# A change to a kernel

A Trainium2 kernel in raw Bass. Each change is traced through the code before it is run; then its result is given, and at the end why.

## The inputs

From the reference program:

~~~python
D_MODEL = 1024
BATCH = 1
SEQ = 512
DEPTH = 2
CHUNK = 64
N_MIXERS = 2
N_A = (DEPTH + 1) // 2
N_B = DEPTH // 2
FOX_HEADS = 16
FOX_HEAD_DIM = D_MODEL // FOX_HEADS
Q_BLOCK = 128
RNN_WIDTH = (4 * D_MODEL // 3) // 128 * 128
RNN_BLOCKS = 16
RNN_BLOCK_W = RNN_WIDTH // RNN_BLOCKS
CONV_WIDTH = 4
RG_C = 8.0
D_FF = (8 * D_MODEL // 3 + 255) // 256 * 256
RMS_EPS = 1e-6
kernel_name = "fox_rglru_macaron_hybrid"
_drawn_inputs = setup_inputs
def setup_inputs(seed: int = 0) -> dict:
    key = jax.random.key(seed)
    ks = jax.random.split(key, 24)
    D, R = D_MODEL, RNN_WIDTH
    a0 = jax.random.uniform(ks[20], (N_B, R), jnp.float32, 0.9, 0.999)
    s0 = a0 ** (1.0 / RG_C)
    return {
        "x": jax.random.normal(ks[0], (BATCH, SEQ, D), jnp.float32),
        "ffn1_norm": _gain(ks[1], (DEPTH, D)),
        "ffn1_w_gu": _normal(ks[2], (DEPTH, D, 2 * D_FF), D),
        "ffn1_w_down": _normal(ks[3], (DEPTH, D_FF, D), D_FF),
        "mix_norm": _gain(ks[4], (DEPTH, D)),
        "ffn2_norm": _gain(ks[5], (DEPTH, D)),
        "ffn2_w_gu": _normal(ks[6], (DEPTH, D, 2 * D_FF), D),
        "ffn2_w_down": _normal(ks[7], (DEPTH, D_FF, D), D_FF),
        "fox_w_in": _normal(ks[8], (N_A, D, 3 * D + FOX_HEADS), D),
        "fox_b_f": 2.0 + 0.5 * jax.random.normal(ks[9], (N_A, FOX_HEADS), jnp.float32),
        "fox_w_out": _normal(ks[10], (N_A, D, D), D),
        "lru_w_in": _normal(ks[11], (N_B, D, 2 * R), D),
        "lru_conv_w": _normal(ks[12], (N_B, CONV_WIDTH, R), CONV_WIDTH),
        "lru_conv_b": 0.02 * jax.random.normal(ks[13], (N_B, R), jnp.float32),
        "lru_w_a": _normal(ks[14], (N_B, RNN_BLOCKS, RNN_BLOCK_W, RNN_BLOCK_W), RNN_BLOCK_W),
        "lru_b_a": 0.02 * jax.random.normal(ks[15], (N_B, R), jnp.float32),
        "lru_w_i": _normal(ks[16], (N_B, RNN_BLOCKS, RNN_BLOCK_W, RNN_BLOCK_W), RNN_BLOCK_W),
        "lru_b_i": 0.02 * jax.random.normal(ks[17], (N_B, R), jnp.float32),
        "lru_lambda": jnp.log(s0) - jnp.log1p(-s0),
        "lru_w_out": _normal(ks[18], (N_B, R, D), R),
        "final_norm": _gain(ks[19], (D,)),
    }
def setup_inputs(seed=0):
    import zlib
    import numpy as np
    out = dict(_drawn_inputs(seed))
    spreads = {}
    factors = {'lru_b_a': 34.257, 'lru_b_i': 21.804}
    for name, (base, spread) in spreads.items():
        noise = np.random.default_rng([zlib.crc32(name.encode()), seed]).standard_normal(out[name].shape)
        drawn = base * np.exp(spread * noise) if base else spread * noise
        out[name] = __import__('jax').numpy.asarray(drawn.astype(out[name].dtype))
    for name, factor in factors.items():
        out[name] = (out[name] * factor).astype(out[name].dtype)
    return out
~~~

## The kernel

This version passes the check below. Parts that the changes do not touch are left out, as marked.

~~~python
from contextlib import ExitStack
import numpy as np
import concourse.bass as bass
from concourse import mybir
F32 = mybir.dt.float32
F32R = mybir.dt.float32r
ALU = mybir.AluOpType
ACT = mybir.ActivationFunctionType
AX = mybir.AxisListType
ts = bass.ts
P = 128
T = 512
D = 1024
DEPTH = 2
HEADS = 16
HEAD_DIM = D // HEADS
R = (4 * D // 3) // 128 * 128
LRU_BLOCKS = 16
LRU_BLOCK = R // LRU_BLOCKS
TAPS = 4
RG_C = 8.0
D_FF = (8 * D // 3 + 255) // 256 * 256
EPS = 1e-6
KD = D // P
KF = D_FF // P
KR = R // P
TT = T // P
# ... lines 28 to 38 left out
COL_CONV_W = COL_GAIN + N_NORMS * KD
COL_CONV_B = COL_CONV_W + TAPS * KR
COL_B_A = COL_CONV_B + KR
COL_B_I = COL_B_A + KR
# ... lines 43 to 56 left out
BASE, COLS, UNIT_COLS = {}, {}, []
for _kind, _n, _cols in STREAM:
    BASE[_kind], COLS[_kind] = len(UNIT_COLS), _cols
# ... lines 60 to 66 left out
FREED = {"gu0": 0, "qk": KF, "gu1": KF + KD, "gu2": 2 * KF + KD, "gu3": 3 * KF + KD}
def build_trunk(nc, x_t, params, gu, down, qk, f_w, v_w, fox_out, rec, gates, gate_br, lru_out, out_t):
    ctx = ExitStack()
    with ctx:
        base = (nc.sbuf_base + 31) // 32 * 32
        nc_room = nc.sbuf_bytes_remaining
        ctx.enter_context(nc.sbuf_tensor("slab", [P, (nc.sbuf_bytes_remaining - 64) // 4], F32))
        end = [0]
        def place(at, name, cols, dt=F32, parts=P):
            return nc.alloc_sbuf_tensor_at(name, [parts, cols], dt, offset=base + 4 * at)
        def area(cols):
            at = end[0]
            end[0] = at + (cols + 7) // 8 * 8
            return at
        def sb(name, cols, dt=F32, parts=P):
            return place(area(cols), name, cols, dt, parts)
        def sem(name):
            return ctx.enter_context(nc.semaphore(name))
# ... lines 85 to 91 left out
        sq_at = area(2 * T)
        sq = place(sq_at, "sq", 2 * T)
        ones = sb("ones", P)
        ident = sb("ident", P)
        ident_r = sb("ident_r", P, F32R)
        mask_r = sb("mask_r", P, F32R)
        eps = sb("eps", 1)
        r_tok = sb("r_tok", TT)
# ... lines 100 to 108 stand in the diff
        assert 4 * end[0] + 64 <= nc_room, (4 * end[0], nc_room)
        xg_hi = place(xg_area, "xg_hi", KD * T, F32R)
        xg_lo = place(xg_area + KD * T, "xg_lo", KD * T, F32R)
        h_hi = place(h_area, "h_hi", KF * T, F32R)
        h_lo = place(h_area + KF * T, "h_lo", KF * T, F32R)
        g_buf = [place(t_area + i * T, f"g_buf{i}", T) for i in range(2)]
        u_buf = [place(t_area + (2 + i) * T, f"u_buf{i}", T) for i in range(2)]
        q_raw = place(h_area, "q_raw", KD * T)
        k_raw = place(h_area + KD * T, "k_raw", KD * T)
        o_hi = place(h_area, "o_hi", KD * T, F32R)
        o_lo = place(h_area + KD * T, "o_lo", KD * T, F32R)
# ... lines 120 to 141 stand in the diff
        xc_lo = place(h_area + 3 * KR * T, "xc_lo", KR * T, F32R)
        q_lru = place(h_area + 2 * KR * T, "q_lru", KR * T)
        gt = place(h_area + 3 * KR * T, "gt", KR * T)
        rec_pad = [place(t_area + i * (T + 8), f"rec_pad{i}", T + TAPS - 1) for i in range(2)]
        den = place(t_area + 2 * (T + 8), "den", T)
        gi = [place(sq_at + i * T, f"gi{i}", T) for i in range(2)]
        ps = [ctx.enter_context(nc.psum_tensor(f"ps{b}", [P, T], F32)) for b in range(8)]
        BANK_DOWN, BANK_SSQ, BANK_TOK, BANK_F = 4, 6, 7, 5
        BANK_PT, BANK_O, BANK_GATE, BANK_V = 4, 6, 4, 4
# ... lines 151 to 155 left out
        unit_done = sem("unit_done")
        pair_free = sem("pair_free")
# ... lines 158 to 171 left out
        h_ready = sem("h_ready")
        tok_mm = sem("tok_mm")
        tok_sqrt = sem("tok_sqrt")
        tok_ready = sem("tok_ready")
        f_step = sem("f_step")
        f_exp = sem("f_exp")
# ... lines 178 to 187 stand in the diff
        max_done = sem("max_done")
        exp_done = sem("exp_done")
        rcp_done = sem("rcp_done")
        prob_ready = sem("prob_ready")
        pt_done = sem("pt_done")
        pt_hi_done = sem("pt_hi_done")
        pt_ready = sem("pt_ready")
        pv_done = sem("pv_done")
        o_hi_done = sem("o_hi_done")
        o_ready = sem("o_ready")
# ... lines 198 to 225 left out
        def f32(ap):
            return ap.bitcast(F32)
        def rolled(eng, n, body, first=0, last=0, unroll=2):
            for k in range(first):
                body(k, k % unroll)
            turns = (n - first - last) // unroll
            if turns > 0:
                with eng.Fori(0, turns) as i:
                    for s in range(unroll):
                        body(i * unroll + (first + s), (first + s) % unroll)
            for k in range(first + max(turns, 0) * unroll, n):
# ... lines 237 to 242 stand in the diff
            sp_.dma_start(par[:], params).then_inc(par_in, 16)
            for k in range(KD // 2):
                sp_.dma_start(x[:, ts(k, T)], x_t[k]).then_inc(x_tile_in[k], 16)
            def load(dram, base, cols):
                def body(k, s):
                    u = k + base
                    slot = (base + s) % 2
                    if not (isinstance(u, int) and u < 2):
                        sp_.wait_ge(unit_ready, u - 1)
                    sp_.dma_start(w_raw[slot][:, 0:cols],
                                  dram[bass.ds(k, 1)].rearrange("a p n -> (a p) n")).then_inc(raw_in[slot], 16)
# ... lines 254 to 265 left out
        def _(pool):
            pool.memset(eps[:], EPS).then_inc(consts, 1)
            pool.memset(ones[:], 1.0).then_inc(consts, 1)
            pool.memset(ident[:], 1.0).then_inc(consts, 1)
            pool.memset(f32(mask_r[:]), 0.0).then_inc(consts, 1)
            pool.wait_ge(consts, 4)
            pool.affine_select(out=ident[:], in_=ident[:], compare_op=ALU.is_equal, fill=0.0, base=0,
                               pattern=[[-1, P]], channel_multiplier=1).then_inc(consts, 1)
            pool.affine_select(out=mask_r[:], in_=f32(mask_r[:]), compare_op=ALU.is_ge, fill=MASKED, base=0,
                               pattern=[[-1, P]], channel_multiplier=1).then_inc(consts, 1)
# ... lines 276 to 298 stand in the diff
                pe.matmul(dst, a_hi, b_hi, start=start, stop=False)
                pe.matmul(dst, a_hi, b_lo, start=False, stop=False)
                return pe.matmul(dst, a_lo, b_hi, start=False, stop=stop)
            def sum_squares(n):
                pe.wait_ge(ssq_added, KD * (n + 1))
                pe.matmul(ps[BANK_SSQ][:], ones[:], ssq[:], start=True, stop=True).then_inc(ssq_mm, 1)
            def pair_unit(base, pair_base, src_hi, src_lo, bank_free, ready=None, after_first=None):
                def body(j, s):
                    u = j + base
                    slot, bank = (base + s) % 2, 2 * ((pair_base + s) % 2)
                    first = isinstance(j, int) and j == 0
                    pe.wait_ge(unit_ready, u + 1)
                    bank_free(j)
                    for k in range(KD):
                        if first and ready:
                            ready(k)
                        for t in range(2):
                            b = ts(2 * k + t, P)
                            last = mm3(ps[bank + t][:], w_hi[slot][:, b], w_lo[slot][:, b],
                                       src_hi[:, ts(k, T)], src_lo[:, ts(k, T)], k == 0, k == KD - 1)
                    last.then_inc(unit_done, 1)
# ... lines 320 to 329 left out
            def ffn(f, n):
# ... lines 331 to 338 left out
                def down_tile(m, s):
                    bank = BANK_DOWN + s
                    first = isinstance(m, int) and m == 0
                    for half in range(2):
# ... lines 343 to 347 left out
                        for kk in range(HALF_F):
                            k = half * HALF_F + kk
                            if first:
                                pe.wait_ge(h_ready, KF * f + k + 1)
                            last = mm3(ps[bank][:], w_hi[slot][:, ts(kk, P)], w_lo[slot][:, ts(kk, P)],
                                       h_hi[:, ts(k, T)], h_lo[:, ts(k, T)], k == 0, k == KF - 1)
                        last.then_inc(unit_done, 1)
                rolled(pe, KD, down_tile, first=2)
            def fox(n):
                def first_stats():
                    sum_squares(n)
                    for tt in range(TT):
                        last = pe.matmul(ps[BANK_TOK][:, tt:tt + 1], ssq[:, ts(tt, P)], ones[:, 0:1],
                                         start=True, stop=True)
                    last.then_inc(tok_mm, 1)
                rolled(pe, KD, pair_unit(BASE["qk"], PAIR_BASE["qk"], xg_hi, xg_lo,
                                         after_two(pair_free, FREED["qk"], 1), xg_wait(n), first_stats), first=2)
                u = BASE["f"]
                pe.wait_ge(unit_ready, u + 1)
                for k in range(KD):
                    last = mm3(ps[BANK_F][:], w_hi[u % 2][:, ts(k, P)], w_lo[u % 2][:, ts(k, P)],
                               xg_hi[:, ts(k, T)], xg_lo[:, ts(k, T)], k == 0, k == KD - 1)
                last.then_inc(unit_done, 1)
                for c in range(2):
                    for half in range(2):
                        u = BASE["v"] + 2 * c + half
                        pe.wait_ge(unit_ready, u + 1)
                        if c == 0 and half == 0:
                            pe.wait_ge(f_step, 1)
                            pe.wait_ge(r_ready, n + 1)
                            pe.wait_ge(tok_ready, 1)
                        if c == 1 and half == 0:
                            pe.wait_ge(pair_free, FREED["qk"] + KD)
                        for kk in range(KD // 2):
                            k = half * (KD // 2) + kk
                            for tt in range(TT):
                                at_ = slice(k * T + tt * P, k * T + (tt + 1) * P)
                                wc = ts(kk, T)
                                last = mm3(ps[BANK_V * (1 - c) + tt][:], xg_hi[:, at_], xg_lo[:, at_],
# ... lines 387 to 445 stand in the diff
                g = 0
                for i in range(4):
                    u = BASE["gates"] + i
                    pe.wait_ge(unit_ready, u + 1)
                    blk = 0
                    for m0 in range(GATE_HALF):
# ... lines 452 to 457 left out
                        for t, k in enumerate(BAND[m]):
                            last = mm3(ps[BANK_GATE + g % 4][:], w_hi[u % 2][:, ts(blk, P)], w_lo[u % 2][:, ts(blk, P)],
                                       xc_hi[:, ts(k, T)], xc_lo[:, ts(k, T)], t == 0, t == len(BAND[m]) - 1)
                            blk += 1
                        last.then_inc(unit_done if m0 == GATE_HALF - 1 else gate_mm, 1)
# ... lines 463 to 465 left out
                def out_tile(m, s):
# ... lines 467 to 473 left out
                    for k in range(KR):
                        if isinstance(m, int) and m == 0:
                            pe.wait_ge(y_ready, k + 1)
                        last = mm3(ps[bank][:], w_hi[slot][:, ts(k, P)], w_lo[slot][:, ts(k, P)],
                                   xc_hi[:, ts(k, T)], xc_lo[:, ts(k, T)], k == 0, k == KR - 1)
                    last.then_inc(unit_done, 1)
# ... lines 480 to 489 left out
        def _(act):
# ... lines 491 to 513 left out
            def ffn(f, n):
                gu_k, down_k = f"gu{f}", f"down{f}"
                def gu_unit(j, s):
# ... lines 517 to 519 left out
                    act.wait_ge(g_ready, j + (KF * f + 1))
# ... lines 521 to 528 left out
            def fox(n):
                def qk_unit(j, s):
                    if isinstance(j, int) and j == 0:
                        root(n)
                        act.wait_ge(tok_mm, 1)
                        act.activation(r_tok[:], ps[BANK_TOK][:, 0:TT], ACT.Sqrt, scale=1.0 / D, bias=eps[:])\
                            .then_inc(tok_sqrt, 1)
# ... lines 536 to 538 left out
                act.wait_ge(f_step, 2)
                act.activation(fl_b[:], fl_a[:], ACT.Abs).then_inc(f_exp, 1)
                act.wait_ge(f_exp, 1)
                act.activation(fl_b[:], fl_b[:], ACT.Exp, scale=-1.0).then_inc(f_exp, 1)
                act.wait_ge(f_exp, 2)
                act.activation(fl_b[:], fl_b[:], ACT.Ln, scale=1.0, bias=ones[0:HEADS, 0:1]).then_inc(f_exp, 1)
                for i in range(4):
                    u = BASE["v"] + i
                    hi_split(u + 2, 0, u % 2)
                    if i % 2 == 1:
                        c = i // 2
                        act.wait_ge(unit_done, u + 1)
                        act.wait_ge(tok_ready, 1)
# ... lines 552 to 615 stand in the diff
                    for t in range(2):
                        x_tile(n + 1, j * 2 + t, t)
                rolled(act, KD // 2, out_unit, last=2)
            def lru(n):
                def rec_unit(j, s):
                    if isinstance(j, int) and j == 0:
                        root(n)
                    hi_split(j + (BASE["rec"] + 2), PAIR, (BASE["rec"] + s) % 2)
                    for t in range(2):
                        m = j * 2 + t
                        act.wait_ge(rec_ready, m + 1)
                        act.activation(xc[:, ts(m, T)], rec_pad[t][:, 0:T], ACT.Identity,
                                       scale=par[:, bass.ds(m + COL_CONV_W, 1)],
                                       bias=par[:, bass.ds(m + COL_CONV_B, 1)]).then_inc(tap0_done, 1)
                    for t in range(2):
                        m = j * 2 + t
                        act.wait_ge(conv_step, j * 6 + (5 + t))
                        act.activation(xc_hi[:, ts(m, T)], xc[:, ts(m, T)], ACT.Copy).then_inc(xc_hi_done, 1)
# ... lines 634 to 636 left out
                for i in range(4):
                    for m0 in range(GATE_HALF):
                        m = (i // 2) * GATE_HALF + m0
                        if m0 == GATE_HALF - 1:
                            act.wait_ge(unit_done, BASE["gates"] + i + 1)
                        else:
                            act.wait_ge(gate_mm, i * (GATE_HALF - 1) + m0 + 1)
                        if i % 2 == 0:
                            act.activation(r_gate[:, ts(m, T)], ps[BANK_GATE + g % 4][:], ACT.Sigmoid,
                                           bias=col(COL_B_A, m)).then_inc(gate_out, 1)
                        else:
                            if m >= 2:
                                act.wait_ge(gi_used, m - 1)
                            act.activation(gi[m % 2][:], ps[BANK_GATE + g % 4][:], ACT.Sigmoid,
                                           bias=col(COL_B_I, m)).then_inc(gate_out, 1)
# ... lines 652 to 703 left out
        def _(dve):
# ... lines 705 to 735 left out
            def ffn(f, n):
                gu_k, down_k = f"gu{f}", f"down{f}"
                def gu_unit(j, s):
# ... lines 739 to 743 left out
                    dve.tensor_tensor(g_buf[s][:], ps[bank][:], r_bc[:], ALU.mult).then_inc(g_ready, 1)
                    dve.tensor_tensor(u_buf[s][:], ps[bank + 1][:], r_bc[:], ALU.mult).then_inc(pair_free, 1)
                    lo_split(j + (BASE[gu_k] + 2), PAIR, (BASE[gu_k] + s) % 2)
                    dve.wait_ge(silu_done, c + 1)
                    dve.wait_ge(pair_free, j + (FREED[gu_k] + 1))
                    dve.tensor_tensor(u_buf[s][:], g_buf[s][:], u_buf[s][:], ALU.mult).then_inc(h_made, 1)
# ... lines 750 to 755 left out
                def down_tile(m, s):
                    u = m * 2 + (BASE[down_k] + 2)
                    lo_split(u, DOWN, BASE[down_k] % 2)
                    dve.wait_ge(unit_done, u)
# ... lines 760 to 764 left out
            def fox(n):
                def qk_unit(j, s):
                    bank = 2 * ((PAIR_BASE["qk"] + s) % 2)
                    if isinstance(j, int) and j == 0:
                        make_r(n)
                        dve.wait_ge(tok_sqrt, 1)
                        dve.reciprocal(r_tok[:], r_tok[:]).then_inc(tok_ready, 1)
                    dve.wait_ge(unit_done, j + (BASE["qk"] + 1))
                    dve.tensor_tensor(q_raw[:, ts(j, T)], ps[bank][:], r_bc[:], ALU.mult)
                    dve.tensor_tensor(k_raw[:, ts(j, T)], ps[bank + 1][:], r_bc[:], ALU.mult).then_inc(pair_free, 1)
                    lo_split(j + (BASE["qk"] + 2), PAIR, (BASE["qk"] + s) % 2)
                rolled(dve, KD, qk_unit, first=2, last=2)
                dve.wait_ge(unit_done, BASE["f"] + 1)
                hp = slice(0, HEADS)
                dve.tensor_tensor(fl_a[:], ps[BANK_F][hp, :], r_bc[hp, :], ALU.mult).then_inc(f_step, 1)
# ... lines 780 to 856 stand in the diff
                    dve.wait_ge(unit_done, j + (BASE["fox_out"] + 1))
                    for t in range(2):
                        update_x(n + 1, j * 2 + t, bank + t, 1.0)
                    norm_low(n + 1, j * 2)
                    dve.wait_ge(xg_hi_done, j * 2 + (KD * (n + 1) + 2))
# ... lines 862 to 869 left out
            def lru(n):
                dve.memset(rec_pad[0][:, 0:TAPS - 1], 0.0)
                dve.memset(rec_pad[1][:, 0:TAPS - 1], 0.0)
                def rec_unit(j, s):
# ... lines 874 to 876 left out
                    dve.wait_ge(unit_done, j + (BASE["rec"] + 1))
# ... lines 878 to 881 left out
                    for tap in range(1, TAPS):
                        for t in range(2):
# ... lines 884 to 889 left out
                            dve.scalar_tensor_tensor(out=xm, in0=rec_pad[t][:, tap:tap + T],
                                                     scalar=par[:, bass.ds(m + (COL_CONV_W + tap * KR), 1)],
                                                     in1=xm, op0=ALU.mult, op1=ALU.add).then_inc(conv_step, 1)
# ... lines 893 to 978 left out
            def step(ins):
                n_step[0] += 1
                ins.then_inc(lam_step, 1)
                dve.wait_ge(lam_step, n_step[0])
# ... lines 983 to 1065 left out
~~~

## The check

Each version is built for the chip and then run in the instruction-level simulator with its race detector on. The run must end, and the outputs must be finite and agree with the reference within bounds. A version can fail by a data race, a semaphore race, a deadlock, NaN or inf, wrong values, a read of memory that it has not written, or a refusal by the build. The simulator fills memory that was never written with NaN and refuses most reads of bytes that still belong to an earlier tile.

## Change 1, to the kernel above

~~~diff
--- before.py
+++ after.py
@@ -100,9 +100,9 @@
         lru_c = sb("lru_c", KR)
         lru_nc = sb("lru_nc", KR)
         sp = sb("sp", 6 * KR)
-        neg_max = sb("neg_max", 2 * TT)
-        row_sum = sb("row_sum", 2 * TT)
-        row_rcp = sb("row_rcp", 2 * TT)
+        neg_max = sb("neg_max", TT)
+        row_sum = sb("row_sum", TT)
+        row_rcp = sb("row_rcp", TT)
         xg_area = area(2 * KD * T)
         h_area = area(2 * KF * T)
         t_area = area(4 * T)
@@ -120,22 +120,25 @@
         at = 2 * KD * T
         v_raw = place(h_area + at, "v_raw", TT * D)
         at += TT * D
-        head = [place(h_area + at + i * 4 * T, f"head{i}", 4 * T, F32R, HEAD_DIM + 2) for i in range(2)]
-        at += 8 * T
-        PROB_COLS = P * TT * (TT + 1) // 2
-        prob = [place(h_area + at + i * PROB_COLS, f"prob{i}", PROB_COLS) for i in range(2)]
-        at += 2 * PROB_COLS
-        v_hi = [place(h_area + at + i * T, f"v_hi{i}", TT * P, F32R) for i in range(2)]
-        v_lo = [place(h_area + at + (2 + i) * T, f"v_lo{i}", TT * P, F32R) for i in range(2)]
+        forget = [place(h_area + at + i * 2 * T, f"forget{i}", 2 * T, F32R) for i in range(2)]
         at += 4 * T
-        one_zero = place(h_area + at, "one_zero", 2 * T, F32R, 1)
-        pt_hi = [place(xg_area + (2 * i) * TT * T, f"pt_hi{i}", TT * T, F32R) for i in range(2)]
-        pt_lo = [place(xg_area + (2 * i + 1) * TT * T, f"pt_lo{i}", TT * T, F32R) for i in range(2)]
+        QK_COLS, V_COLS, BLOCK_COLS = 6 * T, 2 * TT * P, P * TT * (TT + 1) // 2
+        qk_at = [h_area + at, xg_area]
+        at += QK_COLS
+        v_at = [h_area + at, xg_area + QK_COLS]
+        at += 2 * V_COLS
+        prob = place(h_area + at, "prob", BLOCK_COLS)
+        at += BLOCK_COLS
+        assert at <= 2 * KF * T
+        qk_split = [place(qk_at[i], f"qk_split{i}", QK_COLS, F32R) for i in range(2)]
+        v_hi = [place(v_at[i], f"v_hi{i}", V_COLS, F32R) for i in range(2)]
+        v_lo = [place(v_at[i] + V_COLS, f"v_lo{i}", V_COLS, F32R) for i in range(2)]
+        pt_at = xg_area + QK_COLS + 2 * V_COLS
+        pt_hi = place(pt_at, "pt_hi", BLOCK_COLS, F32R)
+        pt_lo = place(pt_at + BLOCK_COLS, "pt_lo", BLOCK_COLS, F32R)
+        assert pt_at + 2 * BLOCK_COLS <= xg_area + 2 * KD * T
         f_pack = place(t_area, "f_pack", 4 * T, F32R, HEADS)
-        head_tmp = place(sq_at, "head_tmp", 2 * T)
-        fl_a = place(h_area + 2 * KD * T + TT * D, "fl_a", T, F32, HEADS)
-        fl_b = place(h_area + 2 * KD * T + TT * D + T, "fl_b", T, F32, HEADS)
-        fl_c = place(h_area + 2 * KD * T + TT * D + 2 * T, "fl_c", T, F32, HEADS)
+        fl_a, fl_b, fl_c = (place(qk_at[0] + i * T, f"fl_{'abc'[i]}", T, F32, HEADS) for i in range(3))
         r_gate = place(h_area, "r_gate", KR * T)
         xc = place(h_area + KR * T, "xc", KR * T)
         xc_hi = place(h_area + 2 * KR * T, "xc_hi", KR * T, F32R)
@@ -178,10 +181,9 @@
         f_packed = sem("f_packed")
         rows_in = [sem(f"rows_in{i}") for i in range(2)]
         v_raw_done = sem("v_raw_done")
-        q_tmp = sem("q_tmp")
-        k_tmp = sem("k_tmp")
-        head_hi = sem("head_hi")
-        head_ready = sem("head_ready")
+        pads = sem("pads")
+        qk_hi_done = sem("qk_hi_done")
+        qk_ready = sem("qk_ready")
         v_hi_done = sem("v_hi_done")
         v_ready = sem("v_ready")
         scores_done = sem("scores_done")
@@ -237,6 +239,13 @@
                 body(k, k % unroll)
         def pair_of(h):
             return h // 2
+        def v_of_pair(pair):
+            return v_raw[:].rearrange("p (t c n) -> p t c n", t=TT, n=HEAD_DIM)[:, :, bass.ds(pair * 2, 2), :]
+        def v_view(ap):
+            return ap.rearrange("p (t c n) -> p t c n", t=TT, n=HEAD_DIM)[:, :, 0:4:3, :]
+        def ahead(step, h, s, i):
+            if not (isinstance(h, int) and h + i // TT >= HEADS):
+                step(h + i // TT, s + i // TT, i % TT)
         block = ctx.enter_context(nc.Block())
         @block.sync
         def _(sp_):
@@ -276,23 +285,42 @@
             pool.wait_ge(consts, 6)
             pool.tensor_copy(ident_r[:], ident[:]).then_inc(consts, 1)
             pool.sem_inc(pt_ready, 2)
-            pool.sem_inc(pv_done, 2)
             pool.sem_inc(o_ready, 2)
+            n_pads = [0]
+            def pad(ap, value):
+                if n_pads[0]:
+                    pool.wait_ge(pads, n_pads[0])
+                pool.memset(f32(ap), value).then_inc(pads, 1)
+                n_pads[0] += 1
+            def pad_q(i):
+                pad(qk_split[i][HEAD_DIM:P, 0:2 * T], 0.0)
+                pad(qk_split[i][0:HEAD_DIM, 2 * T:4 * T], 0.0)
+            def pad_v(i):
+                pad(v_hi[i][:], 0.0)
+                pad(v_lo[i][:], 0.0)
+            pool.wait_ge(unit_done, BASE["qk"])
+            for i in range(2):
+                pad(forget[i][:], 0.0)
+                pad(forget[i][32:34, 0:T], 1.0)
+                pad(forget[i][0:2, T:2 * T], 1.0)
+            pad_v(0)
+            pool.wait_ge(pads, 8)
             pool.wait_ge(f_packed, 1)
-            for i in range(2):
-                odd = head[i][:].rearrange("p (a b n) -> p a b n", a=2, b=2)
-                src = one_zero[:].rearrange("p (a n) -> p a n", a=2)
-                pool.dma_start(odd[HEAD_DIM:HEAD_DIM + 1, :, 1, :], src).then_inc(rows_in[i], 16)
-                pool.dma_start(odd[HEAD_DIM + 1:HEAD_DIM + 2, :, 0, :], src).then_inc(rows_in[i], 16)
-            def rows(h, s):
+            pad_q(0)
+            def rows(h):
+                b = h % 2
                 if h >= 2:
                     pool.wait_ge(scores_done, (h - 1) * TT)
-                slots = head[s][:].rearrange("p (a b n) -> p a b n", a=2, b=2)
-                src = f_pack[h:h + 1, :].rearrange("p (a n) -> p a n", a=4)
-                pool.dma_start(slots[HEAD_DIM:HEAD_DIM + 1, :, 0, :], src[:, 0:2, :]).then_inc(rows_in[s], 16)
-                pool.dma_start(slots[HEAD_DIM + 1:HEAD_DIM + 2, :, 1, :], src[:, 2:4, :]).then_inc(rows_in[s], 16)
-            for h in range(HEADS):
-                rows(h, h % 2)
+                for a, (row, at_) in enumerate(((0, 0), (1, 0), (32, T), (33, T))):
+                    pool.dma_start(forget[b][row:row + 1, at_:at_ + T],
+                                   f_pack[h:h + 1, ts(a, T)]).then_inc(rows_in[b], 16)
+            rows(0)
+            rows(1)
+            pool.wait_ge(unit_done, BASE["fox_out"])
+            pad_q(1)
+            pad_v(1)
+            for h in range(2, HEADS):
+                rows(h)
         @block.tensor
         def _(pe):
             def mm3(dst, a_hi, a_lo, b_hi, b_lo, start, stop):
@@ -387,59 +415,56 @@
                                            w_hi[u % 2][:, wc], w_lo[u % 2][:, wc], k == 0, k == KD - 1)
                         last.then_inc(unit_done, 1)
                 def scores(h, s, i):
-                    b = s % 2
+                    b, e = (s // 2) % 2, 2 * T * (s % 2)
                     w = (i + 1) * P
-                    rows = slice(0, HEAD_DIM + 2)
-                    op = [head[b][rows, ts(a, T)] for a in range(4)]
+                    q_hi, q_lo = (qk_split[b][:, e + a * T + i * P:e + a * T + (i + 1) * P] for a in range(2))
+                    k_hi, k_lo = (qk_split[b][:, (4 + a) * T:(4 + a) * T + w] for a in range(2))
                     if i == 0:
-                        pe.wait_ge(head_ready, h + 1)
-                        pe.wait_ge(rows_in[b], h * 16 + (64 - 16 * b))
+                        pe.wait_ge(qk_ready, pair_of(h) + 1)
+                        pe.wait_ge(rows_in[s % 2], h * 32 + (64 - 32 * (s % 2)))
                     if isinstance(h, int) and h == 0:
                         pe.wait_ge(v_raw_done, 2 * TT)
                     else:
-                        pe.wait_ge(exp_done, (h - 1) * TT + (i + 1))
-                    dst = ps[i][:, 0:w]
-                    pe.matmul(dst, op[0][:, ts(i, P)], op[1][:, 0:w], start=True, stop=False)
-                    pe.matmul(dst, op[0][:, ts(i, P)], op[3][:, 0:w], start=False, stop=False)
-                    pe.matmul(dst, op[2][:, ts(i, P)], op[1][:, 0:w], start=False, stop=False)
+                        pe.wait_ge(exp_done, h * TT + (i + 1 - TT))
+                    mm3(ps[i][:, 0:w], q_hi, q_lo, k_hi, k_lo, True, False)
+                    pe.matmul(ps[i][:, 0:w], forget[s % 2][:, ts(i, P)], forget[s % 2][:, T:T + w],
+                              start=False, stop=False)
                     pe.matmul(ps[i][:, i * P:w], ident_r[:], mask_r[:], start=False, stop=True)\
                         .then_inc(scores_done, 1)
-                def transposes(h, s, j):
-                    b = s % 2
-                    if j == 0:
-                        pe.wait_ge(prob_ready, (h + 1) * TT)
-                    pe.wait_ge(pt_ready, h * TT + (j + 1))
-                    for i in range(j, TT):
-                        at_ = P * (i * (i + 1) // 2 + j)
-                        last = pe.transpose(ps[BANK_PT + j % 2][:, ts(i, P)], prob[b][:, at_:at_ + P], ident[:])
+                def transposes(h, s, i):
+                    at_ = P * (i * (i + 1) // 2)
+                    pe.wait_ge(prob_ready, h * TT + (i + 1))
+                    pe.wait_ge(pt_ready, h * TT + (i + 1))
+                    for j in range(i + 1):
+                        last = pe.transpose(ps[BANK_PT + i % 2][:, ts(j, P)], prob[:, at_ + j * P:at_ + (j + 1) * P],
+                                            ident[:])
                     last.then_inc(pt_done, 1)
-                def values(h, s, j):
-                    b, vb = s % 2, (s // 2) % 2
-                    if j == 0:
+                def values(h, s, i):
+                    vb, even = (s // 2) % 2, s % 2 == 0
+                    if even and i == 0:
                         pe.wait_ge(v_ready, pair_of(h) + 1)
-                        pe.wait_ge(o_ready, h + 1)
-                    pe.wait_ge(pt_ready, h * TT + (j + 3))
-                    dst = ps[BANK_O + b][:, j * P:T]
-                    kk = slice(j * T + j * P, (j + 1) * T)
-                    last = mm3(dst, v_hi[vb][:, ts(j, P)], v_lo[vb][:, ts(j, P)], pt_hi[b][:, kk], pt_lo[b][:, kk],
-                               j == 0, j == TT - 1)
-                    if j == TT - 1:
+                        pe.wait_ge(o_ready, pair_of(h) + 1)
+                    pe.wait_ge(pt_ready, h * TT + (i + 3))
+                    for j in range(i + 1):
+                        vc = slice((2 * j + s % 2) * P, (2 * j + s % 2 + 1) * P)
+                        pc = slice(P * (i * (i + 1) // 2 + j), P * (i * (i + 1) // 2 + j + 1))
+                        last = mm3(ps[BANK_O + vb][:, ts(i, P)], v_hi[vb][:, vc], v_lo[vb][:, vc],
+                                   pt_hi[:, pc], pt_lo[:, pc], even and i == 0 and j == 0,
+                                   not even and i == TT - 1 and j == i)
+                    if i == TT - 1 and not even:
                         last.then_inc(pv_done, 1)
                 def attend(h, s):
-                    more = not (isinstance(h, int) and h == HEADS - 1)
-                    for j in range(TT):
-                        if more:
-                            scores(h + 1, s + 1, j)
-                        transposes(h, s, j)
-                        if j >= 1:
-                            values(h, s, j - 1)
-                    values(h, s, TT - 1)
+                    for i in range(TT):
+                        ahead(transposes, h, s, i + 1)
+                        ahead(scores, h, s, i + 4)
+                        values(h, s, i)
                 for i in range(TT):
                     scores(0, 0, i)
+                transposes(0, 0, 0)
                 rolled(pe, HEADS, attend, last=4, unroll=4)
                 rolled(pe, KD // 2, pair_unit(BASE["fox_out"], PAIR_BASE["fox_out"], o_hi, o_lo,
                                               after_two(x_new, KD * n, 2),
-                                              lambda k: pe.wait_ge(o_ready, 2 * (k + 1) + 2)), first=2)
+                                              lambda k: pe.wait_ge(o_ready, k + 3)), first=2)
             def lru(n):
                 rolled(pe, KR // 2, pair_unit(BASE["rec"], PAIR_BASE["rec"], xg_hi, xg_lo, after_two(rec_ready, 0, 2),
                                               xg_wait(n), lambda: sum_squares(n)), first=2)
@@ -552,64 +577,53 @@
                         for tt in range(TT):
                             act.activation(v_raw[:, tt * D + c * T:tt * D + (c + 1) * T], ps[BANK_V * (1 - c) + tt][:],
                                            ACT.Copy, scale=r_tok[:, tt:tt + 1]).then_inc(v_raw_done, 1)
-                def v_split(pair, vb):
-                    if not (isinstance(pair, int) and pair == 0):
-                        act.wait_ge(pv_done, pair * 2)
-                    act.wait_ge(v_raw_done, 2 * TT)
-                    src = v_raw[:].rearrange("p (t n) -> p t n", t=TT)[:, :, ts(pair, P)]
-                    act.activation(v_hi[vb][:].rearrange("p (t n) -> p t n", t=TT), src, ACT.Copy)\
-                        .then_inc(v_hi_done, 1)
-                def expand(h, s):
-                    b, ro, pair = s % 2, HEAD_DIM * (s % 2), pair_of(h)
-                    if isinstance(h, int) and h == 0:
-                        act.wait_ge(tok_sqrt, 1)
-                    else:
-                        act.wait_ge(head_ready, h)
-                    act.wait_ge(pair_free, FREED["qk"] + KD)
-                    act.activation(head_tmp[0:HEAD_DIM, 0:T], q_raw[ro:ro + HEAD_DIM, ts(pair, T)], ACT.Copy,
-                                   scale=HEAD_DIM ** -0.5).then_inc(q_tmp, 1)
-                    act.wait_ge(q_tmp, h + 1)
-                    act.wait_ge(k_tmp, h + 1)
-                    if not (isinstance(h, int) and h < 2):
-                        act.wait_ge(scores_done, (h - 1) * TT)
-                    act.activation(head[b][0:HEAD_DIM, 0:2 * T], head_tmp[0:HEAD_DIM, :], ACT.Copy)\
-                        .then_inc(head_hi, 1)
+                def q_split(pair, b, e):
+                    ro = slice(HEAD_DIM * e, HEAD_DIM * (e + 1))
+                    act.activation(qk_split[b][ro, 2 * e * T:(2 * e + 1) * T], q_raw[ro, ts(pair, T)], ACT.Copy,
+                                   scale=HEAD_DIM ** -0.5).then_inc(qk_hi_done, 1)
+                def k_split(pair, b):
+                    act.activation(qk_split[b][:, 4 * T:5 * T], k_raw[:, ts(pair, T)], ACT.Copy).then_inc(qk_hi_done, 1)
+                def v_split(pair, b):
+                    act.activation(v_view(v_hi[b][:]), v_of_pair(pair), ACT.Copy).then_inc(v_hi_done, 1)
                 def exp_block(h, s, i):
-                    b = s % 2
                     w, at_ = (i + 1) * P, P * (i * (i + 1) // 2)
                     act.wait_ge(max_done, h * TT + (i + 1))
-                    if not (isinstance(h, int) and h < 2):
-                        act.wait_ge(pt_done, (h - 1) * TT)
-                    act.activation(prob[b][:, at_:at_ + w], ps[i][:, 0:w], ACT.Exp,
-                                   bias=neg_max[:, b * TT + i:b * TT + i + 1],
-                                   accum_out=row_sum[:, b * TT + i:b * TT + i + 1]).then_inc(exp_done, 1)
+                    act.activation(prob[:, at_:at_ + w], ps[i][:, 0:w], ACT.Exp, bias=neg_max[:, i:i + 1],
+                                   accum_out=row_sum[:, i:i + 1]).then_inc(exp_done, 1)
+                def pt_high(h, s, i):
+                    w, at_ = (i + 1) * P, P * (i * (i + 1) // 2)
+                    act.wait_ge(pt_done, h * TT + (i + 1))
+                    act.activation(pt_hi[:, at_:at_ + w], ps[BANK_PT + i % 2][:, 0:w], ACT.Copy).then_inc(pt_hi_done, 1)
                 def attend(h, s):
-                    more = not (isinstance(h, int) and h == HEADS - 1)
-                    b = s % 2
-                    for j in range(TT):
-                        if more:
-                            exp_block(h + 1, s + 1, j)
-                        act.wait_ge(pt_done, h * TT + (j + 1))
-                        if j == 0:
-                            act.wait_ge(pv_done, h + 1)
-                        act.activation(pt_hi[b][:, j * T + j * P:(j + 1) * T], ps[BANK_PT + j % 2][:, j * P:T],
-                                       ACT.Copy).then_inc(pt_hi_done, 1)
-                    if not (isinstance(h, int) and h + 2 >= HEADS):
-                        if s % 4 != 3:
-                            expand(h + 2, s + 2)
-                    act.wait_ge(pv_done, h + 3)
-                    if s % 4 == 3 and not (isinstance(h, int) and h + 2 >= HEADS):
-                        expand(h + 2, s + 2)
-                    if s % 2 == 0 and not (isinstance(h, int) and h + 2 >= HEADS):
-                        v_split(pair_of(h) + 1, (s // 2 + 1) % 2)
-                    ro, pair = HEAD_DIM * b, pair_of(h)
-                    act.activation(o_hi[ro:ro + HEAD_DIM, ts(pair, T)], ps[BANK_O + b][ro:ro + HEAD_DIM, :], ACT.Copy)\
-                        .then_inc(o_hi_done, 1)
-                expand(0, 0)
-                expand(1, 1)
+                    nb = (s // 2 + 1) % 2
+                    more = not (isinstance(h, int) and h + 2 >= HEADS)
+                    for i in range(TT):
+                        ahead(pt_high, h, s, i + 1)
+                        ahead(exp_block, h, s, i + 3)
+                        if more and s % 2 == 0 and i == 1:
+                            q_split(pair_of(h) + 1, nb, 0)
+                        if more and s % 2 == 0 and i == 2:
+                            k_split(pair_of(h) + 1, nb)
+                        if more and s % 2 == 0 and i == 3:
+                            q_split(pair_of(h) + 1, nb, 1)
+                        if more and s % 2 == 1 and i == 1:
+                            v_split(pair_of(h) + 1, nb)
+                    if s % 2 == 1:
+                        act.wait_ge(pv_done, pair_of(h) + 1)
+                        act.activation(o_hi[:, ts(pair_of(h), T)], ps[BANK_O + (s // 2) % 2][:], ACT.Copy)\
+                            .then_inc(o_hi_done, 1)
+                act.wait_ge(pair_free, FREED["qk"] + KD)
+                act.wait_ge(pads, 10)
+                q_split(0, 0, 0)
+                k_split(0, 0)
+                q_split(0, 0, 1)
+                act.wait_ge(v_raw_done, 2 * TT)
                 v_split(0, 0)
-                for i in range(TT):
-                    exp_block(0, 0, i)
+                exp_block(0, 0, 0)
+                exp_block(0, 0, 1)
+                pt_high(0, 0, 0)
+                exp_block(0, 0, 2)
+                act.wait_ge(pads, 14)
                 rolled(act, HEADS, attend, last=4, unroll=4)
                 def out_unit(j, s):
                     hi_split(j + (BASE["fox_out"] + 2), PAIR, (BASE["fox_out"] + s) % 2)
@@ -780,77 +794,84 @@
                 dve.wait_ge(f_step, 1)
                 dve.tensor_scalar(fl_a[:], fl_a[:], par[hp, COL_B_F:COL_B_F + 1], None, ALU.add).then_inc(f_step, 1)
                 lo_split(BASE["f"] + 2, 0, BASE["f"] % 2)
-                dve.memset(f32(one_zero[:, 0:T]), 1.0).then_inc(f_step, 1)
-                dve.memset(f32(one_zero[:, T:2 * T]), 0.0).then_inc(f_step, 1)
                 dve.memset(fl_c[:], 1.0).then_inc(f_step, 1)
                 dve.wait_ge(f_exp, 3)
                 dve.scalar_tensor_tensor(out=fl_a[:], in0=fl_a[:], scalar=0.0, in1=fl_b[:], op0=ALU.min,
                                          op1=ALU.subtract).then_inc(f_step, 1)
+                dve.wait_ge(f_step, 4)
+                dve.tensor_tensor_scan(fl_b[:], fl_c[:], fl_a[:], 0.0, ALU.mult, ALU.add).then_inc(f_step, 1)
+                dve.wait_ge(f_step, 5)
+                dve.tensor_copy(f_pack[:, 0:T], fl_b[:]).then_inc(f_step, 1)
                 dve.wait_ge(f_step, 6)
-                dve.tensor_tensor_scan(fl_b[:], fl_c[:], fl_a[:], 0.0, ALU.mult, ALU.add).then_inc(f_step, 1)
+                dve.tensor_tensor(f_pack[:, T:2 * T], fl_b[:], f32(f_pack[:, 0:T]), ALU.subtract).then_inc(f_step, 1)
                 dve.wait_ge(f_step, 7)
-                dve.tensor_copy(f_pack[:, 0:T], fl_b[:]).then_inc(f_step, 1)
-                dve.wait_ge(f_step, 8)
-                dve.tensor_tensor(f_pack[:, T:2 * T], fl_b[:], f32(f_pack[:, 0:T]), ALU.subtract).then_inc(f_step, 1)
-                dve.wait_ge(f_step, 9)
                 dve.tensor_scalar(f_pack[:, 2 * T:4 * T], f32(f_pack[:, 0:2 * T]), -1.0, None, ALU.mult)\
                     .then_inc(f_packed, 1)
                 for i in range(4):
                     lo_split(BASE["v"] + i + 2, 0, (BASE["v"] + i) % 2)
-                def expand(h, s):
-                    b, ro, pair = s % 2, HEAD_DIM * (s % 2), pair_of(h)
-                    dve.wait_ge(*((pair_free, FREED["qk"] + KD) if isinstance(h, int) and h == 0 else (head_ready, h)))
-                    dve.tensor_copy(head_tmp[0:HEAD_DIM, T:2 * T], k_raw[ro:ro + HEAD_DIM, ts(pair, T)])\
-                        .then_inc(k_tmp, 1)
-                    dve.wait_ge(head_hi, h + 1)
-                    dve.tensor_tensor(head[b][0:HEAD_DIM, 2 * T:4 * T], head_tmp[0:HEAD_DIM, :],
-                                      f32(head[b][0:HEAD_DIM, 0:2 * T]), ALU.subtract).then_inc(head_ready, 1)
-                def v_split(pair, vb):
+                def q_split(pair, b, e, n_hi):
+                    ro = slice(HEAD_DIM * e, HEAD_DIM * (e + 1))
+                    dve.wait_ge(qk_hi_done, pair * 3 + n_hi)
+                    lo = dve.scalar_tensor_tensor(out=qk_split[b][ro, (2 * e + 1) * T:(2 * e + 2) * T],
+                                                  in0=q_raw[ro, ts(pair, T)], scalar=HEAD_DIM ** -0.5,
+                                                  in1=f32(qk_split[b][ro, 2 * e * T:(2 * e + 1) * T]),
+                                                  op0=ALU.mult, op1=ALU.subtract)
+                    if e == 1:
+                        lo.then_inc(qk_ready, 1)
+                def k_split(pair, b):
+                    dve.wait_ge(qk_hi_done, pair * 3 + 2)
+                    dve.tensor_tensor(qk_split[b][:, 5 * T:6 * T], k_raw[:, ts(pair, T)],
+                                      f32(qk_split[b][:, 4 * T:5 * T]), ALU.subtract)
+                def v_split(pair, b):
                     dve.wait_ge(v_hi_done, pair + 1)
-                    src = v_raw[:].rearrange("p (t n) -> p t n", t=TT)[:, :, ts(pair, P)]
-                    dve.tensor_tensor(v_lo[vb][:].rearrange("p (t n) -> p t n", t=TT), src,
-                                      f32(v_hi[vb][:]).rearrange("p (t n) -> p t n", t=TT), ALU.subtract)\
+                    dve.tensor_tensor(v_view(v_lo[b][:]), v_of_pair(pair), v_view(f32(v_hi[b][:])), ALU.subtract)\
                         .then_inc(v_ready, 1)
                 def max_block(h, s, i):
-                    b = s % 2
                     dve.wait_ge(scores_done, h * TT + (i + 1))
-                    dve.tensor_reduce(neg_max[:, b * TT + i:b * TT + i + 1], ps[i][:, 0:(i + 1) * P], AX.X, ALU.max,
+                    dve.tensor_reduce(neg_max[:, i:i + 1], ps[i][:, 0:(i + 1) * P], AX.X, ALU.max,
                                       negate=True).then_inc(max_done, 1)
-                def normalise(h, s):
-                    b = s % 2
-                    dve.wait_ge(exp_done, (h + 1) * TT)
-                    dve.reciprocal(row_rcp[:, ts(b, TT)], row_sum[:, ts(b, TT)]).then_inc(rcp_done, 1)
-                    dve.wait_ge(rcp_done, h + 1)
+                def normalise(h, s, i):
+                    w, at_ = (i + 1) * P, P * (i * (i + 1) // 2)
+                    dve.wait_ge(exp_done, h * TT + (i + 1))
+                    dve.reciprocal(row_rcp[:, i:i + 1], row_sum[:, i:i + 1]).then_inc(rcp_done, 1)
+                    dve.wait_ge(rcp_done, h * TT + (i + 1))
+                    dve.tensor_scalar(prob[:, at_:at_ + w], prob[:, at_:at_ + w], row_rcp[:, i:i + 1], None, ALU.mult)\
+                        .then_inc(prob_ready, 1)
+                def pt_low(h, s, i):
+                    w, at_ = (i + 1) * P, P * (i * (i + 1) // 2)
+                    dve.wait_ge(pt_hi_done, h * TT + (i + 1))
+                    dve.tensor_tensor(pt_lo[:, at_:at_ + w], ps[BANK_PT + i % 2][:, 0:w], f32(pt_hi[:, at_:at_ + w]),
+                                      ALU.subtract).then_inc(pt_ready, 1)
+                def attend(h, s):
+                    nb = (s // 2 + 1) % 2
+                    more = not (isinstance(h, int) and h + 2 >= HEADS)
                     for i in range(TT):
-                        w, at_ = (i + 1) * P, P * (i * (i + 1) // 2)
-                        dve.tensor_scalar(prob[b][:, at_:at_ + w], prob[b][:, at_:at_ + w],
-                                          row_rcp[:, b * TT + i:b * TT + i + 1], None, ALU.mult).then_inc(prob_ready, 1)
-                def attend(h, s):
-                    more = not (isinstance(h, int) and h == HEADS - 1)
-                    b = s % 2
-                    for j in range(TT):
-                        if more:
-                            max_block(h + 1, s + 1, j)
-                        dve.wait_ge(pt_hi_done, h * TT + (j + 1))
-                        kk = slice(j * T + j * P, (j + 1) * T)
-                        dve.tensor_tensor(pt_lo[b][:, kk], ps[BANK_PT + j % 2][:, j * P:T], f32(pt_hi[b][:, kk]),
-                                          ALU.subtract).then_inc(pt_ready, 1)
-                    if more:
-                        normalise(h + 1, s + 1)
-                    if not (isinstance(h, int) and h + 2 >= HEADS):
-                        expand(h + 2, s + 2)
-                        if s % 2 == 0:
-                            v_split(pair_of(h) + 1, (s // 2 + 1) % 2)
-                    ro, pair = HEAD_DIM * b, pair_of(h)
-                    dve.wait_ge(o_hi_done, h + 1)
-                    dve.tensor_tensor(o_lo[ro:ro + HEAD_DIM, ts(pair, T)], ps[BANK_O + b][ro:ro + HEAD_DIM, :],
-                                      f32(o_hi[ro:ro + HEAD_DIM, ts(pair, T)]), ALU.subtract).then_inc(o_ready, 1)
-                expand(0, 0)
-                expand(1, 1)
+                        ahead(normalise, h, s, i + 2)
+                        ahead(max_block, h, s, i + 3)
+                        ahead(pt_low, h, s, i + 1)
+                        if more and s % 2 == 0 and i == 1:
+                            q_split(pair_of(h) + 1, nb, 0, 1)
+                        if more and s % 2 == 0 and i == 2:
+                            k_split(pair_of(h) + 1, nb)
+                        if more and s % 2 == 0 and i == 3:
+                            q_split(pair_of(h) + 1, nb, 1, 3)
+                        if more and s % 2 == 1 and i == 1:
+                            v_split(pair_of(h) + 1, nb)
+                    if s % 2 == 1:
+                        pair = pair_of(h)
+                        dve.wait_ge(o_hi_done, pair + 1)
+                        dve.tensor_tensor(o_lo[:, ts(pair, T)], ps[BANK_O + (s // 2) % 2][:], f32(o_hi[:, ts(pair, T)]),
+                                          ALU.subtract).then_inc(o_ready, 1)
+                q_split(0, 0, 0, 1)
+                k_split(0, 0)
+                q_split(0, 0, 1, 3)
                 v_split(0, 0)
-                for i in range(TT):
-                    max_block(0, 0, i)
-                normalise(0, 0)
+                max_block(0, 0, 0)
+                max_block(0, 0, 1)
+                normalise(0, 0, 0)
+                max_block(0, 0, 2)
+                normalise(0, 0, 1)
+                pt_low(0, 0, 0)
                 rolled(dve, HEADS, attend, last=4, unroll=4)
                 def out_unit(j, s):
                     bank = 2 * ((PAIR_BASE["fox_out"] + s) % 2)
~~~

### Trace

1. Hunks in order.
- `neg_max`, `row_sum`, `row_rcp`: 2·TT to TT columns.
- Layout: `head`, `one_zero`, `head_tmp` go. `forget[2]`, `qk_split[2]`, `v_hi/v_lo[2]` (now 1024 columns) come, with single `prob`, `pt_hi`, `pt_lo`; `fl_a..c` move onto `qk_split[0]`.
- Semaphores: `pads`, `qk_hi_done`, `qk_ready` replace four.
- Helpers: `v_of_pair`, `v_view`, `ahead`.
- Pool: zero padding, forget rows by DMA, no initial `pv_done`.
- PE: scores, transposes and values pipelined per query block; `o_ready` and `pv_done` count pairs.
- ACT and DVE: matching stages; `f_step` renumbered.

2. Placement. KD=8, TT=4, KF=22, T=512. In h_area: q_raw/k_raw 0..8192, v_raw to 12288, forget to 14336, qk_split[0] to 17408, v_hi/v_lo[0] to 19456, prob (1280) to 20736, below 22528. In xg_area: qk_split[1] 0..3072, v_hi/v_lo[1] to 5120, pt_hi to 6400, pt_lo to 7680, below 8192. The three small buffers round to 8 columns as before. Space holds.

3. `fl_*` on qk_split[0]. Pool's `pad_q(0)` clears rows 0:64 of 2T:4T, over `fl_c`. Is the scan finished? It follows `pool.wait_ge(f_packed, 1)`, and DVE signals that after waiting on `f_step` 7. ACT's q_hi lands on `fl_a` only after `act.wait_ge(pads, 10)`. DVE increments are 1, 2, memset 3, min 4, scan 5, copy 6, subtract 7; waits 4, 5, 6, 7 match, as does ACT's 2.

4. Pads. Per forget buffer 3, twice, is 6; `pad_v(0)` gives 8; `pad_q(0)` 10; buffer 1 adds 4, giving 14. Each pad waits for the previous, so the ones over the zeros are ordered. Early pads wait `unit_done >= BASE["qk"]`, when the down matmuls have read h_hi/h_lo. Buffer 1 lies over xg, which the V matmuls read; `pool.wait_ge(unit_done, BASE["fox_out"])` covers them if the four v units directly precede fox_out. The STREAM table is left out, but `hi_split(u + 2, ...)` and the unit arithmetic fit that order.

5. Does everyone reading padding see it? PE gets q padding through pads 10, `qk_hi_done`, `qk_ready`; pair 1 through ACT's pads 14, placed before `attend`. Forget padding precedes the DMAs because Pool waits 8. V padding reaches PE through `v_ready`. No NaN column remains: q zeros occupy rows 64:128 for even and 0:64 for odd, k fills all rows.

6. Forget rows. Stationary rows 0,1 are F hi, lo and rows 32,33 are 1; moving rows 0,1 are 1 and 32,33 are -hi, -lo. The product is F_q - F_k. Four DMAs give 64 per head and buffer. PE wait: h=0: 64; h=1: 32+32=64; h=2: 128; h=15: 480+32=512, eight heads. Rewriting for h waits `(h - 1) * TT`, the completion of head h-2, so increments of two heads cannot mix. The starts 0, 32, 64 are quadrant starts; the DMAs write single rows.

7. Views. `v_view` on 1024 columns has c=4; `0:4:3` selects c=0 and 3. Block 2j+0 is [v_even, 0], block 2j+1 is [0, v_odd]. `v_of_pair` has matching shape [128,4,2,64]. Three free dims fit the 3-D patterns that the Trainium skill's DVE operand page gives for tensor_tensor, since partitions are not among the encoded steps. The scalar_tensor_tensor inputs both start at the same partition, 0 or 64.

8. PSUM accumulation. `start` is true only for even head, i=0, j=0. Are columns 128..511 stale? The Trainium skill's PSUM page says that first_mm clears bits over the whole bank and written quadrants; output has 128 partitions, so later first writes to other columns overwrite. The odd head adds zeros to partitions 0:64 and its values to 64:128. Stop comes at odd, i=3, j=3, where `pv_done` rises. Reuse of bank 6 by pair 2 waits `o_ready >= 3`: initial 2 plus pair 0. Correct. fox_out waits 3..10 against 2+8.

9. Loop schedule, with N=4h+i. PE at N: T(N+1), S(N+4), V(N). ACT: H(N+1), E(N+3). DVE: normalise(N+2), max(N+3), L(N+1). `rolled` gives three turns of heads 0..11, then 12..15 in Python; at h=15 `ahead` drops head 16. Can this cycle? T(N+1) needs normalise(N+1) and L(N-1), both earlier. H(N+1) needs T(N+1). E(N+3) needs max(N+3), which needs S(N+3) from PE step N-1. L(N+1) needs H(N+1), placed first on ACT. Prologue: DVE M0 M1 N0 M2 N1 L0 against ACT E0 E1 H0 E2 and PE S0..S3 T0 resolves. The pads 14 wait needs only Pool and finished V units. No cycle.

10. Single-buffer reuse. prob block i: E(N+4) runs at ACT step N+1, after H(N) waited for `pt_done` N+1, so the old transposes finished. pt_hi: H(N) waits T(N), issued after V(N-4); the tensor engine page states that matmuls complete in program order. DVE's old read of pt_hi is closed by T(N)'s `pt_ready >= N+1`, meaning L(N-2) done; this also frees bank 4+N%2. neg_max: max(N+4) follows S(N+4), which waited E(N). row_sum: E(N+4) follows max(N+4), issued after the reciprocal for N was waited on through `rcp_done`. row_rcp passes the same chain through `prob_ready`.

11. Pair buffers. For pair p+1, q_split comes at ACT step 8p+1, after E(8p+4), so S(8p-1), last user of that buffer, is complete. Hi counts 3·pair+1, 2, 3 match q0, k, q1. `qk_ready` p+2 is wanted at PE step 8p+4, supplied at DVE step 8p+3. v_split at 8p+5 follows `pv_done >= p`. h=13 still makes v for pair 7; h=14 makes nothing.

12. o_hi/o_lo overlay q_raw/k_raw of the same pair, at the end of head 2p+1; those reads ended before `qk_ready` p+1. xg of the next norm is written after a fox_out unit is done, hence after all attention matmuls. Scores banks 0..3 reused by fox_out: PE passed `pt_ready` for V(63), which implies every exp finished.

13. Builder rules. Is a memset through `f32(...)` legal for bytes later read as F32R by matmul? Values are 0 and 1, exact in any rounding. The Trainium skill does not say that such a producer is refused, and the printed code writes mask_r by memset through the same view, though it rewrites that afterwards. This leaves a residual doubt.

14. Weighing. No race, cycle, miscounted wait or unwritten operand was found. The riskiest new access is ACT and DVE writing buffer 1 over xg beside Pool's padding; `act.wait_ge(pads, 14)` with the `unit_done` wait closes it. The forecast is a pass, with the F32R padding as the main reservation.

Verdict before the run: it passes the check (chance of passing: 80 in 100).

### Result

The version passed the check.

## Why change 1 passed

A near version failed with a data race:

~~~text
RaceCondition: Serialization hazard (Pool instruction with Q7 core 2 writing SBUF partitions 32-47 then Pool instruction with Q7 core 0 writing SBUF partitions 32-47): the earlier instruction is Pool instruction #16 and engine Pool is only synchronized with Pool instructions through #14 when the current instruction issues; two Q7 cores both reading, or both writing, the same 16 SBUF partitions at the same time can corrupt data and hang the Pool engine (seen on trn2 hardware). Make the Pool engine wait for the earlier instruction's completion before it issues the current one.
Earlier instruction:
[cut]
~~~

From that version to this one (the hunks that bear on the fault; one other is left out):

~~~diff
--- before.py
+++ after.py
@@ -287,18 +287,24 @@
             pool.sem_inc(pt_ready, 2)
             pool.sem_inc(o_ready, 2)
+            n_pads = [0]
+            def pad(ap, value):
+                if n_pads[0]:
+                    pool.wait_ge(pads, n_pads[0])
+                pool.memset(f32(ap), value).then_inc(pads, 1)
+                n_pads[0] += 1
+            def pad_q(i):
+                pad(qk_split[i][HEAD_DIM:P, 0:2 * T], 0.0)
+                pad(qk_split[i][0:HEAD_DIM, 2 * T:4 * T], 0.0)
+            def pad_v(i):
+                pad(v_hi[i][:], 0.0)
+                pad(v_lo[i][:], 0.0)
             pool.wait_ge(unit_done, BASE["qk"])
             for i in range(2):
-                pool.memset(f32(forget[i][:]), 0.0).then_inc(pads, 1)
-            pool.memset(f32(v_hi[0][:]), 0.0).then_inc(pads, 1)
-            pool.memset(f32(v_lo[0][:]), 0.0).then_inc(pads, 1)
-            pool.wait_ge(pads, 2)
-            for i in range(2):
-                pool.memset(f32(forget[i][32:34, 0:T]), 1.0).then_inc(pads, 1)
-                pool.memset(f32(forget[i][0:2, T:2 * T]), 1.0).then_inc(pads, 1)
+                pad(forget[i][:], 0.0)
+                pad(forget[i][32:34, 0:T], 1.0)
+                pad(forget[i][0:2, T:2 * T], 1.0)
+            pad_v(0)
             pool.wait_ge(pads, 8)
             pool.wait_ge(f_packed, 1)
-            def pad_q(i):
-                pool.memset(f32(qk_split[i][HEAD_DIM:P, 0:2 * T]), 0.0).then_inc(pads, 1)
-                pool.memset(f32(qk_split[i][0:HEAD_DIM, 2 * T:4 * T]), 0.0).then_inc(pads, 1)
             pad_q(0)
             def rows(h):
@@ -313,6 +319,5 @@
             pool.wait_ge(unit_done, BASE["fox_out"])
             pad_q(1)
-            pool.memset(f32(v_hi[1][:]), 0.0).then_inc(pads, 1)
-            pool.memset(f32(v_lo[1][:]), 0.0).then_inc(pads, 1)
+            pad_v(1)
             for h in range(2, HEADS):
                 rows(h)
~~~

The easiest place to break was the run of Pool memsets whose operands start at different partitions. `forget[i][:]`, `v_hi[0][:]` and `v_lo[0][:]` start at 0, so Q7 core 2 writes partitions 32-47. `forget[i][32:34, 0:T]` starts at 32, so core 0 serves that same group. The message gives the rule: two cores must not both write the same 16 partitions at once, whichever buffers they write.

The near version issued four full memsets and then `pool.wait_ge(pads, 2)`, which covers the two `forget` buffers only. The message fits: Pool is synchronized through #14, likely the `forget[1]` memset, while #16 is likely `v_lo[0]`, still running when `forget[0][32:34, 0:T]` issues.

In this version `pad` runs `pool.wait_ge(pads, n_pads[0])` before every memset after the first, so no two pads are in flight together. The same helper orders `pad_q`, whose halves start at 64 and 0, against its neighbours and `pad_v(1)`.

A start flag of `even and j == 0` would be a separate fault. By the PSUM page, each later block's start clears the bits of the whole bank, so the odd head would overwrite the even head's first three column blocks. `even and i == 0 and j == 0` avoids it.

On a chip. No chip run of this version is shown, and a pass in the simulator leaves that open.

The trace in hindsight. The forecast was right. The deciding facts are spread over steps 4 to 11, whose counts recompute: 512 for `rows_in` at head 15, 14 pads, `o_ready` 10 for the last output tile. Step 4 noted that "Each pad waits for the previous", but used it only for ordering ones over zeros; it never tested two Q7 cores on one partition group across different buffers, the risk that the near version shows. Step 8 did close the start flag. Step 4 rested on the left-out STREAM order for the `unit_done` waits. The result settles step 13's doubt: build and simulator accept memsets through the `f32` view feeding F32R matmuls.

To carry over. When a change adds Pool memsets whose operands start at different partitions, map Q7 cores from each start partition and check that the wait before each one covers every earlier Pool instruction in which another core writes the same 16 partitions, even in an unrelated buffer.
